# Finer spacing of the split right-hand operands in SBUF, and a new home for the sample rows' index scores

A Trainium2 kernel in raw Bass, reviewed for correctness before it was run.

## The reference

~~~python
import math
import jax, jax.numpy as jnp
from jax import lax
import numpy as np
D_MODEL = 2048
BATCH = 1
SEQ = 256
DEPTH = 1
DEC_BATCH = 1
DEC_SEQ = 32
PAST_LEN = 128
CHUNK = 64
HEAD_DIM = 64
H_A = 12
KV_A = 4
H_IDX = 8
D_IDX = 64
TOPK_MAX = 256
H_B = 10
KV_B = 2
WINDOW = 128
B_PREV = WINDOW // CHUNK
H_C = 10
C_PREV = 8
C_REACH = C_PREV * CHUNK
C_MAX_REL = 256
D_MIX = (H_A + H_B + H_C) * HEAD_DIM
D_FF = 5504
N_BUCKETS = 32
T5_MAX_DIST = 1024
EPS = 1e-6
NEG = -1e30
ATTN_SCALE = HEAD_DIM ** -0.5
IDX_SCALE = (H_IDX * D_IDX) ** -0.5
SPLIT_WIDTHS = (H_A * HEAD_DIM, KV_A * HEAD_DIM, KV_A * HEAD_DIM, H_IDX * D_IDX, D_IDX, H_IDX,
                H_B * HEAD_DIM, KV_B * HEAD_DIM, KV_B * HEAD_DIM,
                H_C * HEAD_DIM, H_C * HEAD_DIM, H_C * HEAD_DIM)
D_IN = sum(SPLIT_WIDTHS)
kernel_name = 'hybrid_streaming_encoder_step'
def rmsnorm(x, g):
    xf = x.astype(jnp.float32)
    y = xf * lax.rsqrt(jnp.mean(xf * xf, axis=-1, keepdims=True) + EPS)
    return (y * g.astype(jnp.float32)).astype(x.dtype)
def swiglu_ffn(x, g, w_gate, w_up, w_down):
    h = rmsnorm(x, g)
    return (jax.nn.silu(h @ w_gate) * (h @ w_up)) @ w_down
def t5_bucket(rel):
    nb = N_BUCKETS // 2
    max_exact = nb // 2
    n = jnp.abs(rel)
    nf = jnp.maximum(n, max_exact).astype(jnp.float32)
    large = max_exact + (jnp.log(nf / max_exact) / math.log(T5_MAX_DIST / max_exact)
                         * (nb - max_exact)).astype(jnp.int32)
    large = jnp.minimum(large, nb - 1)
    return jnp.where(rel > 0, nb, 0) + jnp.where(n < max_exact, n, large)
def t5_bias(rel, table):
    return jnp.moveaxis(table[t5_bucket(rel)], -1, 0)
def clip_bias(rel, table):
    return jnp.moveaxis(table[jnp.clip(rel, -C_MAX_REL, C_MAX_REL) + C_MAX_REL], -1, 0)
def band_rel(n_prev):
    i = jnp.arange(CHUNK)[:, None]
    j = jnp.arange((n_prev + 1) * CHUNK)[None, :]
    return j - n_prev * CHUNK - i
def project(h, w_in, qk_g):
    B, T, _ = h.shape
    z = h @ w_in
    offs = np.cumsum(SPLIT_WIDTHS)[:-1].tolist()
    qa, ka, va, qi, ki, wi, qb, kb, vb, qc, kc, vc = jnp.split(z, offs, axis=-1)
    heads = lambda t, n: t.reshape(B, T, n, HEAD_DIM)
    qa = rmsnorm(heads(qa, H_A), qk_g[0])
    ka = rmsnorm(heads(ka, KV_A), qk_g[1])
    va = heads(va, KV_A)
    qi = qi.reshape(B, T, H_IDX, D_IDX)
    qb = rmsnorm(heads(qb, H_B), qk_g[2])
    kb = rmsnorm(heads(kb, KV_B), qk_g[3])
    vb = heads(vb, KV_B)
    qc = rmsnorm(heads(qc, H_C), qk_g[4])
    kc = rmsnorm(heads(kc, H_C), qk_g[5])
    vc = heads(vc, H_C)
    return qa, ka, va, qi, ki, wi, qb, kb, vb, qc, kc, vc
def attend(q, k, v, bias, mask, sinks):
    B, T, H, _ = q.shape
    KVH = k.shape[2]
    G = H // KVH
    qg = q.reshape(B, T, KVH, G, HEAD_DIM)
    s = jnp.einsum('btkgd,blkd->bkgtl', qg, k).astype(jnp.float32) * ATTN_SCALE
    s = s + bias.astype(jnp.float32).reshape(KVH, G, T, -1)
    if mask is not None:
        s = jnp.where(mask, s, NEG)
    if sinks is None:
        p = jax.nn.softmax(s, axis=-1)
    else:
        sk = sinks.astype(jnp.float32).reshape(KVH, G, 1, 1)
        m = jnp.maximum(jnp.max(s, axis=-1, keepdims=True), sk)
        e = jnp.exp(s - m)
        p = e / (jnp.sum(e, axis=-1, keepdims=True) + jnp.exp(sk - m))
    o = jnp.einsum('bkgtl,blkd->btkgd', p.astype(v.dtype), v)
    return o.reshape(B, T, H, HEAD_DIM)
def band_attention(q, k, v, n_prev, bias, sinks):
    B, S, H, _ = q.shape
    NC = S // CHUNK
    band = (n_prev + 1) * CHUNK
    pad = n_prev * CHUNK
    kp = jnp.pad(k, ((0, 0), (pad, 0), (0, 0), (0, 0)))
    vp = jnp.pad(v, ((0, 0), (pad, 0), (0, 0), (0, 0)))
    qc = jnp.moveaxis(q.reshape(B, NC, CHUNK, H, HEAD_DIM), 1, 0)
    def one(args):
        c, qb = args
        kb = lax.dynamic_slice_in_dim(kp, c * CHUNK, band, axis=1)
        vb = lax.dynamic_slice_in_dim(vp, c * CHUNK, band, axis=1)
        valid = jnp.arange(band) >= pad - c * CHUNK
        return attend(qb, kb, vb, bias, valid[None, None, None, None, :], sinks)
    out = lax.map(one, (jnp.arange(NC), qc))
    return jnp.moveaxis(out, 0, 1).reshape(B, S, H, HEAD_DIM)
def index_scores(qi, ki, wi):
    s = jax.nn.relu(jnp.einsum('bthd,bsd->bths', qi, ki).astype(jnp.float32))
    return jnp.einsum('bths,bth->bts', s, wi.astype(jnp.float32)) * IDX_SCALE
def sparse_attend(q, k, v, idx, valid, qpos, t5_a):
    B, T, H, _ = q.shape
    G = H // KV_A
    gather = jax.vmap(lambda rows, ii: rows[ii])
    ks = gather(k, idx)
    vs = gather(v, idx)
    qg = q.reshape(B, T, KV_A, G, HEAD_DIM)
    bias = t5_a[t5_bucket(idx - qpos[:, None])]
    bias = bias.reshape(B, T, -1, KV_A, G).transpose(0, 3, 4, 1, 2).astype(jnp.float32)
    s = jnp.einsum('btkgd,btnkd->bkgtn', qg, ks).astype(jnp.float32) * ATTN_SCALE + bias
    s = jnp.where(valid[:, None, None], s, NEG)
    p = jax.nn.softmax(s, axis=-1)
    o = jnp.einsum('bkgtn,btnkd->btkgd', p.astype(v.dtype), vs)
    return o.reshape(B, T, H, HEAD_DIM)
def dsa_prompt(qa, ka, va, qi, ki, wi, t5_a):
    B, S = qa.shape[:2]
    NB = S // CHUNK
    k_sel = min(TOPK_MAX, S // 4)
    kpos = jnp.arange(S)
    to_blocks = lambda t: jnp.moveaxis(t.reshape((B, NB, CHUNK) + t.shape[2:]), 1, 0)
    def one(args):
        c, qb, qib, wib = args
        qpos = c * CHUNK + jnp.arange(CHUNK)
        vis_end = (c + 1) * CHUNK
        sc = jnp.where(kpos < vis_end, index_scores(qib, ki, wib), NEG)
        _, idx = lax.top_k(sc, k_sel)
        return sparse_attend(qb, ka, va, idx, idx < vis_end, qpos, t5_a)
    out = lax.map(one, (jnp.arange(NB), to_blocks(qa), to_blocks(qi), to_blocks(wi)))
    return jnp.moveaxis(out, 0, 1).reshape(B, S, H_A, HEAD_DIM)
def dsa_sample(qa, ka, va, qi, ki, wi, t5_a, past_len):
    T = qa.shape[1]
    k_sel = min(TOPK_MAX, ka.shape[1] // 4)
    _, idx = lax.top_k(index_scores(qi, ki, wi), k_sel)
    valid = jnp.ones(idx.shape, dtype=bool)
    return sparse_attend(qa, ka, va, idx, valid, past_len + jnp.arange(T), t5_a)
def mixer_prompt(h, w_in, w_out, qk_g, sinks, c_table, t5_table):
    B, S, _ = h.shape
    qa, ka, va, qi, ki, wi, qb, kb, vb, qc, kc, vc = project(h, w_in, qk_g)
    oa = dsa_prompt(qa, ka, va, qi, ki, wi, t5_table[:, :H_A])
    ob = band_attention(qb, kb, vb, B_PREV, t5_bias(band_rel(B_PREV), t5_table[:, H_A:]), sinks)
    oc = band_attention(qc, kc, vc, C_PREV, clip_bias(band_rel(C_PREV), c_table), None)
    o = jnp.concatenate([oa.reshape(B, S, -1), ob.reshape(B, S, -1), oc.reshape(B, S, -1)], axis=-1) @ w_out
    state = (ka, va, ki, kb[:, -WINDOW:], vb[:, -WINDOW:], kc[:, -C_REACH:], vc[:, -C_REACH:])
    return o, state
def mixer_sample(h, c_ak, c_av, c_aki, c_bk, c_bv, c_ck, c_cv, w_in, w_out, qk_g, sinks, c_table, t5_table):
    B, T, _ = h.shape
    past_len = c_ak.shape[1]
    qa, ka, va, qi, ki, wi, qb, kb, vb, qc, kc, vc = project(h, w_in, qk_g)
    ka_all = jnp.concatenate([c_ak, ka], axis=1)
    va_all = jnp.concatenate([c_av, va], axis=1)
    ki_all = jnp.concatenate([c_aki, ki], axis=1)
    oa = dsa_sample(qa, ka_all, va_all, qi, ki_all, wi, t5_table[:, :H_A], past_len)
    n_b = c_bk.shape[1]
    kb_all = jnp.concatenate([c_bk, kb], axis=1)
    vb_all = jnp.concatenate([c_bv, vb], axis=1)
    rel_b = jnp.arange(n_b + T)[None, :] - n_b - jnp.arange(T)[:, None]
    ob = attend(qb, kb_all, vb_all, t5_bias(rel_b, t5_table[:, H_A:]), None, sinks)
    n_c = c_ck.shape[1]
    kc_all = jnp.concatenate([c_ck, kc], axis=1)
    vc_all = jnp.concatenate([c_cv, vc], axis=1)
    rel_c = jnp.arange(n_c + T)[None, :] - n_c - jnp.arange(T)[:, None]
    oc = attend(qc, kc_all, vc_all, clip_bias(rel_c, c_table), None, None)
    o = jnp.concatenate([oa.reshape(B, T, -1), ob.reshape(B, T, -1), oc.reshape(B, T, -1)], axis=-1) @ w_out
    state = (ka, va, ki, kb_all[:, -n_b:], vb_all[:, -n_b:], kc_all[:, -n_c:], vc_all[:, -n_c:])
    return o, state
def setup_inputs(seed: int = 0) -> dict:
    key = jax.random.key(seed)
    ks = jax.random.split(key, 20)
    nrm = lambda k, shape, s: jax.random.normal(k, shape, jnp.float32) * s
    n_b = min(WINDOW, PAST_LEN)
    n_c = min(C_REACH, PAST_LEN)
    return {
        'x_prompt': nrm(ks[0], (BATCH, SEQ, D_MODEL), 1.0),
        'x_sample': nrm(ks[1], (DEC_BATCH, DEC_SEQ, D_MODEL), 1.0),
        'cache_a_k': nrm(ks[2], (DEPTH, DEC_BATCH, PAST_LEN, KV_A, HEAD_DIM), 1.0),
        'cache_a_v': nrm(ks[3], (DEPTH, DEC_BATCH, PAST_LEN, KV_A, HEAD_DIM), 1.0),
        'cache_a_kidx': nrm(ks[4], (DEPTH, DEC_BATCH, PAST_LEN, D_IDX), 1.0),
        'cache_b_k': nrm(ks[5], (DEPTH, DEC_BATCH, n_b, KV_B, HEAD_DIM), 1.0),
        'cache_b_v': nrm(ks[6], (DEPTH, DEC_BATCH, n_b, KV_B, HEAD_DIM), 1.0),
        'cache_c_k': nrm(ks[7], (DEPTH, DEC_BATCH, n_c, H_C, HEAD_DIM), 1.0),
        'cache_c_v': nrm(ks[8], (DEPTH, DEC_BATCH, n_c, H_C, HEAD_DIM), 1.0),
        'w_in': nrm(ks[9], (DEPTH, D_MODEL, D_IN), D_MODEL ** -0.5),
        'w_out': nrm(ks[10], (DEPTH, D_MIX, D_MODEL), D_MIX ** -0.5),
        'qk_norm': 1.0 + nrm(ks[11], (DEPTH, 6, HEAD_DIM), 0.01),
        'sinks': nrm(ks[12], (DEPTH, H_B), 0.5),
        'c_rel_bias': nrm(ks[13], (DEPTH, 2 * C_MAX_REL + 1, H_C), 0.1),
        't5_rel_bias': nrm(ks[14], (N_BUCKETS, H_A + H_B), 0.1),
        'norm_gains': 1.0 + nrm(ks[15], (DEPTH, 3, D_MODEL), 0.01),
        'w_ffn_gate': nrm(ks[16], (DEPTH, 2, D_MODEL, D_FF), D_MODEL ** -0.5),
        'w_ffn_up': nrm(ks[17], (DEPTH, 2, D_MODEL, D_FF), D_MODEL ** -0.5),
        'w_ffn_down': nrm(ks[18], (DEPTH, 2, D_FF, D_MODEL), D_FF ** -0.5),
    }
def reference(x_prompt, x_sample, cache_a_k, cache_a_v, cache_a_kidx, cache_b_k, cache_b_v, cache_c_k, cache_c_v,
              w_in, w_out, qk_norm, sinks, c_rel_bias, t5_rel_bias, norm_gains, w_ffn_gate, w_ffn_up, w_ffn_down):
    xp = x_prompt
    xs = x_sample
    p_states = []
    s_states = []
    for l in range(DEPTH):
        lw = (w_in[l], w_out[l], qk_norm[l], sinks[l], c_rel_bias[l], t5_rel_bias)
        ffn1 = (norm_gains[l, 0], w_ffn_gate[l, 0], w_ffn_up[l, 0], w_ffn_down[l, 0])
        ffn2 = (norm_gains[l, 2], w_ffn_gate[l, 1], w_ffn_up[l, 1], w_ffn_down[l, 1])
        xp = xp + 0.5 * swiglu_ffn(xp, *ffn1)
        xs = xs + 0.5 * swiglu_ffn(xs, *ffn1)
        op, sp = mixer_prompt(rmsnorm(xp, norm_gains[l, 1]), *lw)
        os_, ss = mixer_sample(rmsnorm(xs, norm_gains[l, 1]), cache_a_k[l], cache_a_v[l], cache_a_kidx[l],
                               cache_b_k[l], cache_b_v[l], cache_c_k[l], cache_c_v[l], *lw)
        xp = xp + op
        xs = xs + os_
        xp = xp + 0.5 * swiglu_ffn(xp, *ffn2)
        xs = xs + 0.5 * swiglu_ffn(xs, *ffn2)
        p_states.append(sp)
        s_states.append(ss)
    p_ak, p_av, p_aki, p_bk, p_bv, p_ck, p_cv = [jnp.stack(t, axis=0) for t in zip(*p_states)]
    s_ak, s_av, s_aki, s_bk, s_bv, s_ck, s_cv = [jnp.stack(t, axis=0) for t in zip(*s_states)]
    return (xp, xs, p_ak, p_av, p_aki, p_bk, p_bv, p_ck, p_cv, s_ak, s_av, s_aki, s_bk, s_bv, s_ck, s_cv)
_drawn_inputs = setup_inputs
def setup_inputs(seed=0):
    import zlib
    import numpy as np
    out = dict(_drawn_inputs(seed))
    spreads = {}
    factors = {'qk_norm': 5.254, 'sinks': 8.0, 'c_rel_bias': 7.729, 't5_rel_bias': 4.903}
    for name, (base, spread) in spreads.items():
        noise = np.random.default_rng([zlib.crc32(name.encode()), seed]).standard_normal(out[name].shape)
        drawn = base * np.exp(spread * noise) if base else spread * noise
        out[name] = __import__('jax').numpy.asarray(drawn.astype(out[name].dtype))
    for name, factor in factors.items():
        out[name] = (out[name] * factor).astype(out[name].dtype)
    return out
~~~

## The kernel before

This version passed the check below.

Parts that the change does not touch are left out, as marked.

~~~python
from contextlib import ExitStack
import numpy as np
import concourse.bass as bass
from concourse import mybir
ALU = mybir.AluOpType
ACT = mybir.ActivationFunctionType
AX_X = mybir.AxisListType.X
F32 = mybir.dt.float32
F32R = mybir.dt.float32r
P = 128
HD = 64
CHUNK = 64
H_A, KV_A, H_IDX, H_B, KV_B, H_C = 12, 4, 8, 10, 2, 10
T5_BUCKETS, T5_MAX_DIST, C_MAX_REL = 32, 1024, 256
EPS = 1e-6
NEG = -1e30
TAKEN = -3e38
ATTN_SCALE = HD ** -0.5
IDX_SCALE = (H_IDX * HD) ** -0.5
VEC = 3 * P
def t5_onehot():
    nb = T5_BUCKETS // 2
    exact = nb // 2
    rel = 127 - np.arange(VEC)
    n = np.abs(rel)
    nf = np.maximum(n, exact).astype(np.float32)
    large = exact + (np.log(nf / np.float32(exact)) / np.float32(np.log(T5_MAX_DIST / exact))
                     * np.float32(nb - exact)).astype(np.int32)
    bucket = np.where(rel > 0, nb, 0) + np.where(n < exact, n, np.minimum(large, nb - 1))
    return (np.arange(T5_BUCKETS)[:, None] == bucket[None, :]).astype(np.float32)
def in_columns():
    widths = (H_A, KV_A, KV_A, H_IDX, 1, H_IDX / HD, H_B, KV_B, KV_B, H_C, H_C, H_C)
    starts = [0]
    for w in widths:
        starts.append(starts[-1] + int(w * HD))
    qa, ka, va, qi, ki, wi, qb, kb, vb, qc, kc, vc, end = starts
    def whole(start):
        return np.arange(start, start + P)
    def heads(a, b):
        return np.concatenate([np.arange(a, a + HD), np.arange(b, b + HD)])
    strips = [whole(qi + i * P) for i in range(4)] + [whole(ki)] + [whole(ka + i * P) for i in range(4)] + [whole(kb), whole(vb)]
    for i in range(5):
        strips += [whole(kc + i * P), whole(qc + i * P), heads(qb + i * HD, qb + (5 + i) * HD), whole(vc + i * P)]
    for i in range(3):
        strips += [heads(qa + (s * 6 + i) * HD, qa + (s * 6 + 3 + i) * HD) for s in range(2)]
    return np.concatenate(strips)
def out_rows():
    pairs = [(6 * g + i, 6 * g + 3 + i) for g in range(2) for i in range(3)]
    pairs += [(H_A + i, H_A + 5 + i) for i in range(5)]
    pairs += [(H_A + H_B + 2 * i, H_A + H_B + 2 * i + 1) for i in range(5)]
    return np.concatenate([np.arange(h * HD, (h + 1) * HD) for pair in pairs for h in pair])
def in_strips(w):
    k, n = w.shape
    return w.reshape(k // P, P, n // P, P).transpose(2, 1, 0, 3).reshape(n, k // P, P)
class Phase:
    def __init__(self, name, strips, tiles, n0, ld0, **more):
        self.name, self.strips, self.tiles, self.n0, self.ld0 = name, strips, tiles, n0, ld0
        self.more = more
def plan_phases(d_tiles, f_tiles):
    phases, n, ld = [], 0, 0
    thirds = [f_tiles - 2 * (f_tiles // 3), f_tiles // 3, f_tiles // 3]
    def add(name, strips, tiles, **more):
        nonlocal n, ld
        phases.append(Phase(name, strips, tiles, n, 0 if name == "wo" else ld, **more))
        n += strips
        ld += 0 if name == "wo" else strips
    for ffn in range(2):
        f0 = 0
        for t, size in enumerate(thirds):
            add("up", 2 * size, d_tiles, ffn=ffn, f0=f0, size=size, first=t == 0)
            add("down", d_tiles, size, ffn=ffn, f0=f0, size=size, last=t == 2)
            f0 += size
        if ffn == 0:
            add("prep", 11, d_tiles)
            add("cb", 20, d_tiles)
            add("a", 6, d_tiles)
            add("wo", d_tiles, 16)
    for a, b in zip(phases, phases[1:]):
        a.next = b
    phases[-1].next = None
    return phases
def encoder_step(nc, x, cak, cav, caki, cbk, cbv, cck, ccv, w_in, w_out, qk_norm, sinks, c_bias, t5_bias,
                 w_gate, w_up, w_down, onehot,
                 yt, pak, pav, paki, pbk, pbv, pck, pcv, sak, sav, saki, sbk, sbv, sck, scv):
    T_P, T_S = pav.shape[2], sav.shape[2]
    D = w_out.shape[0]
    PAST = cav.shape[2]
    D_FF = w_gate.shape[1]
    NT = T_P + T_S
    DT, FT = D // P, D_FF // P
    assert T_P == 2 * P and T_S == 32 and PAST == P and w_out.shape[1:] == (16, P)
    assert cbv.shape[2] == P and ccv.shape[2] == P
    C_ROW = c_bias.shape[1]
    K_P, K_S = T_P // 4, (PAST + T_S) // 4
    phases = plan_phases(DT, FT)
    thirds = [p.more["size"] for p in phases if p.name == "up"][:3]
    ctx = ExitStack()
    with ctx:
        def sb(name, shape, dt=F32, scope=ctx):
            return scope.enter_context(nc.sbuf_tensor(name, shape, dt))
        def sem(name):
            return ctx.enter_context(nc.semaphore(name))
        x_room = sb("gains_and_x", [P, 3 * DT + DT * NT])
        g_cols = x_room[:, 0:3 * DT]
        xT = x_room[:, 3 * DT:3 * DT + DT * NT].rearrange("p (k n) -> p k n", n=NT)
        def right_sides(name, tiles, scope=ctx, tail=0):
            room = sb(name, [P, 2 * tiles * TILE + tail], F32R, scope)
            spread = room[:, PAD:PAD + 2 * tiles * TILE].rearrange("p (t a b) -> p t a b", a=NT // BLOCK, b=APART)[:, :, :, 0:BLOCK]
            return spread[:, 0:tiles], spread[:, tiles:2 * tiles], room
        def blocks(row):
            return row.rearrange("p (a b) -> p a b", b=BLOCK)
        BLOCK, APART, TILE, PAD = 72, 80, 320, 24
        h_hi, h_lo, _ = right_sides("h_hi_and_lo", DT, tail=64)
        raw = [sb(f"raw{s}", [P, 16, P]) for s in range(2)]
        w_hi = [sb(f"w_hi{s}", [P, 16, P], F32R) for s in range(2)]
        w_lo = [sb(f"w_lo{s}", [P, 16, P], F32R) for s in range(2)]
        with ExitStack() as scope:
            below_second = sb("below_second", [P, 2, NT], F32, scope)
            raw_second = [sb(f"raw_second{s}", [P, 16, P], F32, scope) for s in range(2)]
        with ExitStack() as ffn_scope:
            gu_hi, gu_lo, gu_room = right_sides("gu_hi_and_lo", thirds[0], ffn_scope, tail=PAD)
        o_hi, o_lo, o_room = right_sides("o_hi_and_lo", 16, tail=PAD)
        ident = sb("ident", [P, P])
        mean_d = sb("mean_d", [P, P])
        mean_hd = sb("mean_hd", [P, P])
        mean_hd2 = sb("mean_hd2", [P, 2])
        eps = sb("eps", [P, 1])
        qk_cols = sb("qk_cols", [P, 6])
        sink_rows = sb("sink_rows", [P, 2, 5])
        neg_sinks = sb("neg_sinks", [P, 2, 5])
        rstd = sb("rstd", [P, NT])
        table_first = sb("table_first", [P, 3])
        warm = gu_room[:, 0:512]
        KEYS = T_P + PAST + T_S
        kt_a = sb("kt_a", [P, 2, KEYS])
        kt_b = sb("kt_b", [P, KEYS])
        kt_i = sb("kt_i", [P, KEYS])
        kc_cache = sb("kc_cache", [P, 5, P])
        v_a = sb("v_a", [P, 4, 2 * P])
        v_b = sb("v_b", [P, 4, P])
        WIDE = T_P + P
        z_v_wide = sb("z_v", [P, WIDE])
        q_wide = [sb(f"q_n{s}", [P, WIDE]) for s in range(2)]
        with ExitStack() as scope:
            x_sq = sb("x_sq", [P, DT, NT], F32, scope)
        with ExitStack() as scope:
            g_act = sb("g_act", [P, NT], F32, scope)
            g_sig = sb("g_sig", [P, NT], F32, scope)
            u_act = sb("u_act", [P, NT], F32, scope)
            gu = sb("gu", [P, NT], F32, scope)
            y_t = [sb(f"y_t{s}", [P, NT], F32, scope) for s in range(2)]
        z_prep = sb("z_prep", [P, 10, NT])
        z_q = [sb(f"z_q{s}", [P, NT]) for s in range(2)]
        z_k = sb("z_k", [P, NT])
        z_v = z_v_wide[:, 0:NT]
        zw = z_v[HD:HD + H_IDX, :]
        q_n = [q[:, 0:NT] for q in q_wide]
        sq = sb("sq", [P, NT])
        sq_room = z_prep[:, 4:8, :].rearrange("p k n -> p (k n)")
        sq_wide = [sq_room[:, at:at + WIDE] for at in (0, NT, NT + WIDE)]
        sq_set = [t[:, 0:NT] for t in sq_wide]
        key_hi, key_lo = (o_room[:, t * TILE + PAD:t * TILE + PAD + NT] for t in (5, 16 + 5))
        sqx = sq
        sd_x = z_k
        sd = sb("sd", [P, NT + 12])
        rinv = sb("rinv", [P, NT])
        v_c = sb("v_c", [P, 4, P])
        kt_c = sb("kt_c", [P, KEYS])
        sumsq = kt_c[:, 0:NT]
        with ExitStack() as scope:
            t5_rows = sb("t5_rows", [T5_BUCKETS, H_A + H_B], F32, scope)
            hot = sb("hot", [T5_BUCKETS, VEC], F32, scope)
        s_buf = [sb(f"s_buf{s}", [P, 2, T_P]) for s in range(2)]
        s_buf += [z_prep[:, 0:2, 0:T_P], z_prep[:, 2:4, 0:T_P]]
        p_t = [sb(f"p_t{r}", [P, 4, P]) for r in range(3)]
        vec_t5 = p_t[1][0:H_A + H_B, 0:VEC // P, :].rearrange("p k n -> p (k n)")
        first_rows = p_t[0][:, 0:3, :].rearrange("p k n -> p (k n)")
        bias_rev = [sb(f"bias_rev{s}", [P, 2, T_P]) for s in range(2)]
        idx_acc = [first_rows[:, 0:2 * P], first_rows[:, 2 * P:3 * P], sb("idx_acc2", [P, PAST + T_S])]
        a_mask = [sb(f"a_mask{r}", [P, n]) for r, n in enumerate((2 * P, P, PAST + T_S))]
        nmax = [sb(f"nmax{s}", [P, 2]) for s in range(2)]
        snk = [sb(f"snk{s}", [P, 2]) for s in range(2)]
        esnk = [sb(f"esnk{s}", [P, 2]) for s in range(2)]
        esum = [sb(f"esum{s}", [P, 2]) for s in range(2)]
        einv = [sb(f"einv{s}", [P, 2]) for s in range(2)]
        q_scale = sb("q_scale", [P, 12])
        w_tok = sb("w_tok", [P, 3, H_IDX])
        top8 = sb("top8", [P, 8])
        psum = [ctx.enter_context(nc.psum_tensor(f"bank{b}", [P, 512], F32)) for b in range(8)]
        bank_w = psum[0:2]
        bank_s = psum[2:4]
        bank_t = psum[4:6]
        bank_o = psum[6]
        bank_m = psum[7]
        vec_dram = nc.dram_tensor("bias_vectors", (H_A + H_B, VEC), F32, kind="Internal").ap()
        ld = [sem("strip_loaded0"), sem("strip_loaded1")]
        ld_wo = [sem("wo_strip_loaded0"), sem("wo_strip_loaded1")]
        ld_half = [sem("wo_half_strip_loaded0"), sem("wo_half_strip_loaded1")]
        hi_rdy = sem("w_hi_ready")
        lo_rdy = sem("w_lo_ready")
        used = sem("strip_multiplied")
        evac = sem("product_read")
        part_used = sem("wo_strip_half_multiplied")
        x_in = [sem(f"x_piece_loaded{c}") for c in range(5)]
        t5_in = sem("t5_table_and_places_loaded")
        small_in = sem("small_inputs_loaded")
        cache_in = sem("key_caches_loaded")
        vcache_in = sem("v_cache_loaded")
        pool_built = sem("pool_constants_cleared")
        consts = sem("constants_built")
        pads_rdy = sem("unused_rows_and_columns_cleared")
        t5_done = sem("t5_vectors_multiplied")
        t5_rdy = sem("t5_vectors_copied")
        vec_out = sem("bias_vectors_stored")
        first_in = [sem(f"first_pair_piece_loaded{i}") for i in range(9)]
        first_hi = sem("first_pair_piece_hi_ready")
        first_lo = sem("first_pair_piece_lo_ready")
        second_hi = sem("second_pair_first_quarter_hi_ready")
        second_lo = sem("second_pair_first_quarter_lo_ready")
        second_in = [sem("second_pair_strip_loaded0"), sem("second_pair_strip_loaded1")]
        warm_rdy = sem("warm_tile_set")
        x_sq_rdy = sem("first_x_squares_ready")
        sqx_rdy = sem("x_squares_ready")
        acc_rdy = sem("x_squares_summed")
        hhi_rdy = sem("h_hi_ready")
        hlo_rdy = sem("h_lo_ready")
        rstd_rdy = sem("x_rstd_ready")
        sig_rdy = sem("silu_ready")
        gu_rdy = sem("gated_ready")
        guh_rdy = sem("gated_hi_ready")
        gul_rdy = sem("gated_lo_ready")
        m_done = sem("misc_bank_written")
        m_free = sem("misc_bank_read")
        sq_rdy = sem("squares_ready")
        rinv_rdy = sem("inverse_norm_ready")
        qk_rdy = sem("key_tile_normalized")
        set_sq = sem("set_squares_ready")
        key_sq = sem("key_squares_and_upper_part_ready")
        kinv_rdy = sem("key_inverse_norm_ready")
        scale_rdy = sem("query_scales_ready")
        qn_rdy = sem("queries_placed")
        qk_done = sem("scores_done")
        s_add = sem("scores_biased")
        mx_raw = sem("sink_max_step")
        sum_sunk = sem("sink_added")
        mx_rdy = sem("neg_max_ready")
        e_rdy = sem("exponentials_ready")
        r_rdy = sem("inverse_sums_ready")
        p_rdy = sem("probabilities_ready")
        t_done = sem("probabilities_transposed")
        c_done = sem("transposed_copied")
        pv_done = sem("unit_output_done")
        ohi_rdy = sem("output_hi_ready")
        olo_rdy = sem("output_lo_ready")
        bias_ld = [sem("bias_loaded0"), sem("bias_loaded1")]
        bias_rdy = sem("bias_ready")
        window_msk = sem("bias_window_masked")
        kc_rdy = sem("c_key_cache_placed")
        vc_ld = sem("c_value_cache_loaded")
        v_out = sem("v_rows_stored")
        k_out = sem("keys_stored")
        misc_out = sem("cache_tails_stored")
        iq_done = sem("index_products_done")
        irelu = sem("index_relu_done")
        iacc = sem("index_scores_summed")
        mask_rdy = sem("selection_ready")
        y_out = [sem("y_stored0"), sem("y_stored1")]
        y_half = sem("last_y_first_rows_ready")
        pe_passed = sem("narrow_product_begins")
        pool_passed = sem("pool_passed_wait")
        dve_link = sem("vector_step")
        block = ctx.enter_context(nc.Block())
        FIRST = [(0, slice(0, 2)), (0, slice(2, 4)), (1, slice(0, 4)), (0, slice(4, 8)), (1, slice(4, 8)),
                 (0, slice(8, 12)), (0, slice(12, 16)), (1, slice(8, 12)), (1, slice(12, 16))]
        def x_piece(i):
            return [at for at, (s, _) in enumerate(FIRST) if s == 0].index(i)
        def first_no(i):
            return sum(k.stop < DT for _, k in FIRST[:i + 1])
        def early_bank(n):
            return psum[2 + n] if isinstance(n, int) and n < 4 else None
        TOK = [slice(P, 2 * P), slice(0, P), slice(T_P, NT)]
        FULL = [slice(P, 2 * P), slice(0, P), slice(T_P, WIDE)]
        ROWS = [P, P, T_S]
        NKEY = [T_P, P, PAST + T_S]
        KEY0 = [0, 0, T_P]
        CONSTS = 2
        PADS = 7
        IN_STRIP = {"prep": 0, "cb": 11, "a": 31}
        def strip_no(ph, j, s):
            return j * 2 + (ph.n0 + s)
        def buf(ph, s):
            return (ph.n0 + s) % 2
        def raw_tile(ph, j, s):
            n = strip_no(ph, j, s)
            return raw_second[s] if isinstance(n, int) and n in (2, 3) else raw[buf(ph, s)]
        def strip_landed(eng, ph, j, s):
            n = strip_no(ph, j, s)
            if isinstance(n, int) and n in (2, 3):
                eng.wait_ge(second_in[s], 32)
                return
            eng.wait_ge(ld[buf(ph, s)], j * 32 + ((ph.ld0 + s) // 2 * 32 - 32))
        def half_tiles(ph, half):
            return (slice(0, 8), slice(8, ph.tiles))[half ^ (ph.name == "wo")]
        def following(ph, j, s):
            if ph.name == "prep" and j * 2 + s == ph.strips - 1:
                return ph.next, 0, 0
            if s == 0:
                return ph, j, 1
            if isinstance(j, int) and j == ph.strips // 2 - 1 and ph.name != "prep":
                return (ph.next, 0, 0) if ph.next else None
            return ph, j + 1, 0
        def bodies(eng, ph, body, peel_first=False, strips=2):
            count = ph.strips // strips
            start = int(peel_first)
            for j in range(start):
                body(j)
            with eng.Fori(start, count - 1) as i:
                body(i)
            body(count - 1)
        idx_units = [(r, t) for r in range(3) for t in range(4)]
        PREP_ITEMS = {
            5: [("w",), ("i", 0), ("i", 1)],
            6: [("i", 2), ("i", 3)],
            7: [("n", "ka0"), ("i", 4), ("t", 0, 0, 1)],
            8: [("n", "ka1"), ("k", "ki"), ("i", 5), ("i", 6)],
            9: [("v", "va0"), ("k", "ka0"), ("i", 7), ("i", 8), ("t", 0, 1, 4)],
            10: [("v", "va1"), ("k", "ka1"), ("i", 9), ("i", 10), ("t", 0, 4, 7)],
            11: [("n", "kb"), ("v", "vb"), ("i", 11)],
            12: [("k", "kb"), ("t", 0, 7, 8), ("t", 1, 0, 3)],
            13: [("t", 1, 3, 8)],
            14: [("s",), ("t", 2, 0, 2)],
        }
        misc_no, norm_no, kout_no, vout_no = {}, {}, {}, {}
        at = 1 + 1
        for step in range(5, 15):
            for it in PREP_ITEMS[step]:
                if it[0] in "nvws":
                    misc_no[it] = at
                    at += 1
                if it[0] == "n":
                    norm_no[it] = len(norm_no)
                if it[0] == "k":
                    kout_no[it] = len(kout_no)
                if it[0] == "v":
                    vout_no[it] = len(vout_no)
        PREP_MISC = range(1 + 1, at)
        def misc_bank(m):
            return bank_o if isinstance(m, int) and m in PREP_MISC and m % 2 == 0 else bank_m
        KEY_NORMS = len(norm_no)
        MISC_CB, MISC_CB0 = 2, at
        MISC_A0 = MISC_CB0 + 4 * MISC_CB
        MISC_A1 = MISC_A0 + 2
        MISC_END = MISC_A1 + 2 * 2 + 1
        VOUT_PREP, KOUT_PREP = len(vout_no), len(kout_no)
        def norm_source(name):
            kt, z, g = {"ka0": (kt_a[:, 0, :], z_prep[:, 0, :], 1), "ka1": (kt_a[:, 1, :], z_prep[:, 1, :], 1),
                        "kb": (kt_b[:, :], z_prep[:, 8, :], 3), "kc": (kt_c[:, :], z_k[:, :], 5)}[name]
            return z, g, [(kt[:, 0:T_P], slice(0, T_P), slice(0, P)), (kt[:, T_P + PAST:KEYS], slice(T_P, NT), slice(0, P))]
        def scale_no(kind, b, p):
            return b + 1 if kind == "cb" else b * 2 + (p - 4)
        PAIR_TILE = {"c": 11, "b": 6}
        phase = {p.name: p for p in phases if p.name not in ("up", "down")}
        def set_squares(b, which):
            return b * 3 + (which + 1)
        def cb_splits(ph, i):
            ahead = [(ph, i * 2 + 1, 0), (ph, i * 2 + 1, 1)]
            return ahead + [(ph, i * 2 + 2, s) if not isinstance(i, int) or i < 4 else (ph.next, 0, s) for s in range(2)]
        RUN0 = 4 * 6
        def run_scored(v):
            return (2 * v, 2 * v + 1) if 0 <= v < 12 else ()
        def run_outputs(v):
            group, part = divmod(v - 2, 3)
            return [group * 6 + u for u in ((0, 1), (2,), (3, 4, 5))[part]] if v >= 2 else []
        def run_sums(v):
            if v < 2 or v % 3 == 1 or v > 9:
                return None
            p = 1 if v % 3 == 0 else 0
            body = 4 + v // 3 if p else 5 + v // 3
            return MISC_A0 + 1 + (body - 5) * 2 + p, body, p
# ... lines 380 to 398 left out
        def _(sp):
# ... lines 400 to 419 left out
            for ph in phases:
                if ph.name in ("up", "down"):
                    first = 1 if ph.n0 == 0 else 0
                    if first:
# ... lines 424 to 432 left out
                        sp.dma_start(sink_rows[:, :, :].rearrange("p a b -> p (a b)"), bass.AP(sinks.tensor, 0, [[0, P], [1, H_B]])).then_inc(small_in, 16)
                        sp.dma_start(kt_a[:, :, T_P:T_P + PAST], cak.rearrange("(t p) k -> p t k", p=P)).then_inc(cache_in, 16)
                        for c in range(2):
                            sp.dma_start(kt_i[c * HD:(c + 1) * HD, T_P:T_P + PAST], caki).then_inc(cache_in, 16)
                        sp.dma_start(kt_b[:, T_P:T_P + PAST], cbk).then_inc(cache_in, 16)
                        sp.dma_start(kc_cache[:, :, :], cck.rearrange("(t p) k -> p t k", p=P)).then_inc(cache_in, 16)
                        sp.dma_start(v_a[:, 2, :], cav[0, 0].rearrange("t h d -> t (h d)")).then_inc(vcache_in, 16)
# ... lines 440 to 471 left out
        def _(pe):
# ... lines 473 to 522 left out
            def set_sums(m, squares_done, keys, pairs):
# ... lines 524 to 532 left out
                mm.then_inc(m_done, 1)
            def turn_rows(m, tile, width=T_S):
                misc_begin(m)
                for t in range(2):
# ... lines 537 to 550 left out
            def turn_p(U, r, b, slot):
# ... lines 552 to 557 left out
                for c in range(2):
# ... lines 559 to 562 left out
                    else:
                        pe.transpose(bank_t[b][:, c * P:c * P + m], s_buf[slot][0:m, c, 0:P], ident[0:m, 0:m])
                        mm = pe.transpose(bank_t[b][0:T_S, (2 + c) * P:(2 + c) * P + m], s_buf[slot][0:m, c, P:P + T_S],
                                          ident[0:m, 0:m])
                mm.then_inc(t_done, 1)
            def out_v(U, r, pr, v):
# ... lines 569 to 573 left out
                if r < 2:
                    nk = NKEY[r] // P
                    for kc in range(nk):
                        for c in range(2):
                            mm = pe.matmul(out[c], v[:, kc, cols[c]], p_t[r][:, c * nk + kc, :], start=(kc == 0), stop=(kc == nk - 1))
                else:
                    for c in range(2):
                        pe.matmul(out[c], v[:, 2, cols[c]], p_t[r][:, c, 0:T_S], start=True, stop=False)
                    for c in range(2):
                        mm = pe.matmul(out[c], v[:, 3, cols[c]], p_t[r][:, 2 + c, 0:T_S], start=False, stop=True)
                mm.then_inc(pv_done, 1)
            def attention(body, turn, piece, sums):
# ... lines 586 to 824 left out
        def v_place(name):
            if name == "vb":
                cols = slice(0, P)
                flat = lambda t: t[0, 0].rearrange("t h d -> t (h d)")
                return v_b, cols, flat(pbv), flat(sbv)[P - T_S:P], 1
            t = int(name[2])
            cols = slice(t * P, (t + 1) * P)
            flat = lambda x: x[0, 0].rearrange("t h d -> t (h d)")[:, cols]
            return v_a, cols, flat(pav), flat(sav), 0
        def k_place(name):
            if name == "ki":
                return kt_i[0:HD, :], paki, saki, 0
            if name == "kb":
                return kt_b, pbk, sbk[:, P - T_S:P], P
            t = int(name[2])
            rows = slice(t * P, (t + 1) * P)
            return kt_a[:, t, :], pak[rows, :], sak[rows, :], 0
        @block.scalar
        def _(act):
# ... lines 844 to 872 left out
            def h_tile(index, j):
                H = j + DT * index
# ... lines 875 to 893 left out
            def set_deviation(m, b, keys, pairs):
# ... lines 895 to 906 left out
                c0, c1 = NT + 8 + 2 * pairs[0], NT + 8 + 2 * pairs[-1] + 2
                act.activation(sd[0:T_S, c0:c1], misc_bank(m)[0:T_S, c0:c1], ACT.Sqrt, bias=eps[0:T_S, :]).then_inc(m_free, 1)
            def place_v(m, v, cols):
                act.wait_ge(m_done, m + 1)
                act.activation(v[:, 0:2, cols], misc_bank(m)[:, 0:2 * P].rearrange("p (t c) -> p t c", t=2), ACT.Copy)
                act.activation(v[0:T_S, 3, cols], misc_bank(m)[0:T_S, 2 * P:3 * P], ACT.Copy).then_inc(m_free, 1)
            def exps(U, u, sink, sign=1.0):
                b, r = u % 2, u % 3
# ... lines 915 to 922 left out
            def copy_t(U, u, turned=None):
# ... lines 924 to 928 left out
                if r < 2:
                    k = 4 - 2 * r
                    a = act.activation(p_t[r][:, 0:k, :], pt[:, 0:k, :], ACT.Copy)
                else:
                    act.activation(p_t[r][:, 0:2, 0:T_S], pt[:, 0:2, 0:T_S], ACT.Copy)
                    a = act.activation(p_t[r][0:T_S, 2:4, 0:T_S], pt[0:T_S, 2:4, 0:T_S], ACT.Copy)
                a.then_inc(c_done, 1)
            def out_hi(U, p, tile):
                act.wait_ge(pv_done, U + (3 * p + 3))
                act.activation(o_hi[:, tile, :, :], blocks(bank_o[:, 0:NT]), ACT.Copy).then_inc(ohi_rdy, 1)
            def prep_items(step):
                for it in PREP_ITEMS.get(step, []):
# ... lines 941 to 949 left out
                    elif it[0] == "w":
                        act.wait_ge(m_done, misc_no[it] + 1)
                        act.activation(w_tok[:, 0:2, :], misc_bank(misc_no[it])[:, 0:2 * H_IDX].rearrange("p (t c) -> p t c", t=2), ACT.Copy)
                        act.activation(w_tok[0:T_S, 2, :], misc_bank(misc_no[it])[0:T_S, 2 * H_IDX:3 * H_IDX], ACT.Copy).then_inc(m_free, 1)
                    elif it[0] == "i":
                        u = it[1]
# ... lines 956 to 963 left out
            def attention_pairs(body, turn, splits, tiles, sums):
                U = body * 6
# ... lines 966 to 1033 left out
            for ph in phases:
                if ph.name == "up":
                    F0 = sum(p.more["size"] for p in phases[:phases.index(ph)] if p.name == "up")
                    def body(j, ph=ph, F0=F0):
                        F = j + F0
# ... lines 1039 to 1123 left out
        def _(dve):
# ... lines 1125 to 1145 left out
            def h_tile(index, j):
                H = j + DT * index
# ... lines 1148 to 1173 left out
            def set_inverses(m, b, keys, pairs):
# ... lines 1175 to 1177 left out
                c0, c1 = 8 + 2 * pairs[0], 8 + 2 * pairs[-1] + 2
                dve.reciprocal(q_scale[0:T_S, c0:c1], sd[0:T_S, NT + c0:NT + c1]).then_inc(scale_rdy, 1)
                if keys:
                    dve.reciprocal(rinv[:, :], sd[:, 0:NT]).then_inc(kinv_rdy, 1)
# ... lines 1182 to 1189 left out
            def smax(kind, body, u):
                U = body * 6
# ... lines 1192 to 1308 left out
            def prep_items(step):
                for it in PREP_ITEMS.get(step, []):
# ... lines 1311 to 1314 left out
                    elif it[0] == "i":
# ... lines 1316 to 1321 left out
                        for c in range(2):
                            w = w_tok[0:m, [1, 0, 2][r], 2 * t + c:2 * t + c + 1]
                            acc = idx_acc[r][0:m, :]
                            if t == 0 and c == 0:
                                ins = dve.tensor_scalar(acc, s_buf[u % 2][0:m, c, 0:n], w, None, ALU.mult)
# ... lines 1327 to 1332 left out
            def top_keys(r, first, last):
                m, n, rounds = ROWS[r], NKEY[r], (K_P if r < 2 else K_S) // 8
                acc = idx_acc[r][0:m, :]
                if first == 0:
                    dve.wait_ge(iacc, 8 * (r + 1))
                    link(dve.tensor_scalar(acc, acc, IDX_SCALE, None, ALU.mult))
                    if r < 2:
                        link(dve.memset(idx_acc[r][0:CHUNK, n - CHUNK:n], NEG))
                for _ in range(first, last):
                    link(dve.max(top8[0:m, :], acc))
# ... lines 1343 to 1385 left out
            for ph in phases:
                if ph.name == "up":
                    F0 = sum(p.more["size"] for p in phases[:phases.index(ph)] if p.name == "up")
                    def body(j, ph=ph, F0=F0):
                        F = j + F0
# ... lines 1391 to 1474 left out
                elif ph.name == "prep":
# ... lines 1476 to 1489 left out
                    for copy in range(2):
                        for cols, first in ((slice(0, T_P), 0), (slice(T_P, NT), T_P + PAST)):
                            dst = kt_i[copy * HD:(copy + 1) * HD, first:first + cols.stop - cols.start]
                            ins = read(n, b, dst, rows=slice(0, HD), cols=cols)
# ... lines 1494 to 1530 left out
        def _(pool):
# ... lines 1532 to 1535 left out
            pool.wait_ge(consts, 1)
            for pad in (z_v_wide[:, NT:WIDE], q_wide[0][:, NT:WIDE], q_wide[1][:, NT:WIDE], p_t[2][:, 2:4, 0:T_S],
                        v_a[:, 3, :], v_b[:, 3, :], v_c[:, 3, :]):
                pool.memset(pad, 0.0).then_inc(pads_rdy, 1)
# ... lines 1540 to 1542 left out
            for src, dst in ((cbv, sbv), (ccv, scv)):
                pool.dma_start(dst[0, 0, 0:P - T_S], src[0, 0, T_S:P]).then_inc(misc_out, 16)
            for src, dst in ((cbk, sbk), (cck, sck)):
                pool.dma_start(dst[:, 0:P - T_S], src[:, T_S:P]).then_inc(misc_out, 16)
            pool.wait_ge(cache_in, 16 * 5)
            pool.wait_ge(small_in, 16 * 3)
# ... lines 1549 to 1571 left out
            def place_c_cache(i):
                pool.tensor_copy(kt_c[:, T_P:T_P + PAST], kc_cache[:, i, :]).then_inc(kc_rdy, 1)
                pool.wait_ge(kc_rdy, i + 1)
                settled()
# ... lines 1576 to 1604 left out
            def store_v(m, v, cols, prompt, sample, first):
                pool.wait_ge(m_free, m + 1)
                settled()
                pool.dma_start(prompt.rearrange("(t p) c -> p t c", p=P), v[:, first:2, cols]).then_inc(v_out, 16)
                pool.dma_start(sample, v[0:T_S, 3, cols]).then_inc(v_out, 16)
            def store_k(kt, prompt, sample, first):
                pool.dma_start(prompt, kt[:, first:T_P]).then_inc(k_out, 16)
                pool.dma_start(sample, kt[:, T_P + PAST:KEYS]).then_inc(k_out, 16)
            flat = lambda x: x[0, 0].rearrange("t h d -> t (h d)")
            def store_c(m, i):
                cols = bass.ds(i * P, P)
                store_v(m, v_c, slice(0, P), flat(pcv)[:, cols], flat(scv)[P - T_S:P, cols], 0)
                pool.wait_ge(qk_rdy, i + (KEY_NORMS + 1))
                settled()
                store_k(kt_c, pck[cols, :], sck[cols, P - T_S:P], 0)
            prep = next(p for p in phases if p.name == "prep")
            pool.wait_ge(evac, prep.n0 + 1)
# ... lines 1622 to 1673 left out
_INS = ["x_prompt", "x_sample", "cache_a_k", "cache_a_v", "cache_a_kidx", "cache_b_k", "cache_b_v", "cache_c_k", "cache_c_v",
        "w_in", "w_out", "qk_norm", "sinks", "c_rel_bias", "t5_rel_bias", "norm_gains", "w_ffn_gate", "w_ffn_up", "w_ffn_down"]
def kernel(**inputs):
# ... lines 1677 to 1680 left out
    def add_input(name, a):
        a = np.ascontiguousarray(a)
        arrays[f"in_{name}"] = a
        args.append(nc.dram_tensor(f"in_{name}", a.shape, mybir.dt.from_np(a.dtype), kind="ExternalInput").ap())
# ... lines 1685 to 1709 left out
    args.append(nc.dram_tensor("out_y", (width, seq + dec), F32, kind="ExternalOutput").ap())
    for i, (t, h, d) in enumerate(outs):
        args.append(nc.dram_tensor(f"out_{i}", (h * d, t) if i in keys else (depth, batch, t, h, d), F32, kind="ExternalOutput").ap())
# ... lines 1713 to 1722 left out
~~~

## The change

The 288 token columns of each right-hand tile are now stored as eight runs of 36 floats at a pitch of 40, instead of four runs of 72 at a pitch of 80. The first run starts 40 floats into the room. The tile pitch stays at 320, so all tile addressing that goes through `right_sides` and `blocks` follows from the constants. The larger lead-in costs some SBUF, so the index-score accumulator of the sample rows gives up its own tensor. It lives in the first 160 columns of `p_t[1]`, which is idle until attention begins, just as the two prompt accumulators already live in `p_t[0]`.

~~~diff
--- before.py
+++ after.py
@@ -108,9 +108,9 @@
             spread = room[:, PAD:PAD + 2 * tiles * TILE].rearrange("p (t a b) -> p t a b", a=NT // BLOCK, b=APART)[:, :, :, 0:BLOCK]
             return spread[:, 0:tiles], spread[:, tiles:2 * tiles], room
         def blocks(row):
             return row.rearrange("p (a b) -> p a b", b=BLOCK)
-        BLOCK, APART, TILE, PAD = 72, 80, 320, 24
+        BLOCK, APART, TILE, PAD = 36, 40, 320, 40
         h_hi, h_lo, _ = right_sides("h_hi_and_lo", DT, tail=64)
         raw = [sb(f"raw{s}", [P, 16, P]) for s in range(2)]
         w_hi = [sb(f"w_hi{s}", [P, 16, P], F32R) for s in range(2)]
         w_lo = [sb(f"w_lo{s}", [P, 16, P], F32R) for s in range(2)]
@@ -173,11 +173,12 @@
         s_buf = [sb(f"s_buf{s}", [P, 2, T_P]) for s in range(2)]
         s_buf += [z_prep[:, 0:2, 0:T_P], z_prep[:, 2:4, 0:T_P]]
         p_t = [sb(f"p_t{r}", [P, 4, P]) for r in range(3)]
         vec_t5 = p_t[1][0:H_A + H_B, 0:VEC // P, :].rearrange("p k n -> p (k n)")
+        third_rows = p_t[1][:, 0:2, :].rearrange("p k n -> p (k n)")
         first_rows = p_t[0][:, 0:3, :].rearrange("p k n -> p (k n)")
         bias_rev = [sb(f"bias_rev{s}", [P, 2, T_P]) for s in range(2)]
-        idx_acc = [first_rows[:, 0:2 * P], first_rows[:, 2 * P:3 * P], sb("idx_acc2", [P, PAST + T_S])]
+        idx_acc = [first_rows[:, 0:2 * P], first_rows[:, 2 * P:3 * P], third_rows[:, 0:PAST + T_S]]
         a_mask = [sb(f"a_mask{r}", [P, n]) for r, n in enumerate((2 * P, P, PAST + T_S))]
         nmax = [sb(f"nmax{s}", [P, 2]) for s in range(2)]
         snk = [sb(f"snk{s}", [P, 2]) for s in range(2)]
         esnk = [sb(f"esnk{s}", [P, 2]) for s in range(2)]
~~~

## The check

The check is the build for the chip, then a run in the instruction-level simulator with its race detector on. The run must end, and the outputs must be finite and agree with the reference within bounds. The ways it can end:

A. it passes
B. a data race: two accesses to the same memory (SBUF, PSUM or DRAM) that nothing orders, a PSUM bank conflict among them
C. a semaphore race: a wait that different increments can meet, or an increment or clear that is not ordered with a wait and can change what the wait sees
D. deadlock or hang: instructions wait on each other for ever, whether the build finds the cycle, the simulator stops, or the run times out
E. NaN or inf turns up in an output or on the way
F. wrong values: finite, but they differ from the reference by more than the check allows
G. a read of memory that was never written or still holds another tile's data, or an access out of bounds
H. the build refuses the kernel: no space, an operand or instruction that the hardware rules do not allow, or a check of the builder such as low-precision accumulation
I. the chip stops the program with an error

## The review, before the run

**Geometry of the right-hand tiles.** NT = 256 + 32 = 288. `a=NT // BLOCK` is 8, and 8 × 40 = 320 = `TILE`, so `(t a b)` still divides exactly. The last run ends at 7·40 + 36 = 316, inside its tile. `blocks` uses the same `BLOCK`, so sources have shape [P, 8, 36] as destinations do. The number of dimensions is unchanged, only the counts differ. The 4-float gaps are outside the sliced pattern and are never read through it.

**Bounds.** `spread` ends at `PAD + 2 * tiles * TILE`. The h room has tail 64 ≥ 40, and the gu and o rooms have `tail=PAD`, so all three fit.

**Rooms that share an address.** `raw_second` starts 2·288 = 576 floats above the common base of gu and o.
- `gu_hi` tile 0 now covers 40..356, still below 576.
- Tile 1 covers 360..676 and crosses into `raw_second[0]`. The old tile 1 (344..656) did too, and it is produced only from strips 2 and 3.
- `gu_lo` starts at 15·320 + 40 = 4840, above 576 + 4096 = 4672.
- gu needs 9640 floats, below o's 10280. `warm` ends at 512 as before.

**`key_hi` and `key_lo`.** They start at 5·320 + 40 = 1640 and 21·320 + 40 = 6760, and are contiguous for 288. Tile 6 starts at 1960, so they stay inside tile 5 of hi and lo. Both follow `PAD`.

**Space and alignment.** Since gu's room is released before o is allocated, o's growth is 16 floats. The removed `idx_acc2` returns 160. The shift of 64 bytes keeps 32-byte alignment, and the later released scopes move as a whole.

**`idx_acc[2]` on `p_t[1]`: shape and padding.** `third_rows` is 256 wide and 160 columns are used, on rows 0..31. The first product (`t == 0 and c == 0`) writes the accumulator before it is read. The pool's clearing touches `p_t[2][:, 2:4, 0:T_S]`, not `p_t[1]`. For r = 1, `copy_t` rewrites all of `p_t[1][:, 0:2, :]` (k = 2) before `out_v` reads it. No stale index score can reach a product.

**Doubt 1: `vec_t5`.** It occupies `p_t[1][0:22, 0:3, :]` and is the source of the DMA counted by `vec_out`. The vector engine now overwrites it at index unit 8, in prep step 9. Formerly the first overwrite was `copy_t` of attention unit 1. The Trainium skill's DMA page says only the full completion count orders a transfer, so a chain from a `vec_out` wait to step 9 is needed. That wait is not visible. If it precedes work that feeds the mixer norm or early prep, the chain exists. If it sits only before a bias load in cb, the read and write are unordered. The vectors are ready long before prep and the bias buffers are free then, so an early wait is the likelier layout.

**Doubt 2: lifetime.** K_S = 160 // 4 = 40, so r = 2 needs 5 rounds. `("t", 2, 0, 2)` in step 14 does two, and the remaining three are issued in unseen code. They must end before unit 1's `copy_t`. If they follow step 14 before the attention loop, the order is closed: vector queue, `p_rdy`, PE transposes, `t_done`, ACT copy. If they were left to the last peeled cb body, `p_t[1]` would already be overwritten. `idx_acc[0]` and `idx_acc[1]` in `p_t[0]` already rely on the first pattern.

**Semaphores.** No increment or wait changes, and the mask and index counts are the same. A new deadlock or semaphore race has no source in the diff.

**Numerics.** The operands and the order of products are the same.

**Least trusted place:** `third_rows[:, 0:PAST + T_S]` laid over `vec_t5`, and the three late rounds for r = 2. A smaller doubt is an unseen line that indexes the block dimension with literals meant for four blocks.

Chances: A 56%, B 24%, C 2%, D 1%, E 2%, F 9%, G 2%, H 3%, I 1%.

Forecast: A.

## The result

The version failed with a data race.

~~~text
RaceCondition: Single-core race (core 0)
WRITE(p_t1) without proper synchronization with prior op READ(p_t1) that updates bias_vectors_stored to 16, but this WRITE only waited on bias_vectors_stored >= 0. The prior op is SDMA packets on SWDGE queue 0 (qPoolDynamic) engines 0,1,2,3,4,5,6,7,8,9,10 (#4 on engine 0).
Prior Instruction I-10400 :  PL DMACopy wait:S[t5_vectors_copied]>=1 out=[dt.float32@bias_vectors_set:[[384, 22], [1, 384]]] in=[dt.float32@p_t1_set:[[512, 22], [1, 384]]] queue=qPoolDynamic mode=Copy oob_is_err=True cce_op=AluOpType.bypass single_packet=False ant_dge_precooked=False  update:S[bias_vectors_stored]+=16
Current Instruction I-8504 : DVE TensorScalarPtr wait:S[index_relu_done]>=9 out=[dt.float32@p_t1_set:[[512, 32], [1, 160]]] in=[dt.float32@s_buf0_set:[[512, 32], [1, 160]], dt.float32@w_tok_set+16:[[24, 32], [1, 1]]] op0=AluOpType.mult reverse0=False op1=AluOpType.bypass reverse1=False apply_transpose=False is_tensor_scalar_addr=False is_scalar_tensor_tensor=False is_tensor_tensor_scan=False negate_second_output=False  update:S[index_scores_summed]++1
~~~

## The repair

A later version passed the same check. Against the failing version:

~~~diff
--- before.py
+++ after.py
@@ -104,19 +104,20 @@
         g_cols = x_room[:, 0:3 * DT]
         xT = x_room[:, 3 * DT:3 * DT + DT * NT].rearrange("p (k n) -> p k n", n=NT)
         def right_sides(name, tiles, scope=ctx, tail=0):
             room = sb(name, [P, 2 * tiles * TILE + tail], F32R, scope)
             spread = room[:, PAD:PAD + 2 * tiles * TILE].rearrange("p (t a b) -> p t a b", a=NT // BLOCK, b=APART)[:, :, :, 0:BLOCK]
             return spread[:, 0:tiles], spread[:, tiles:2 * tiles], room
         def blocks(row):
             return row.rearrange("p (a b) -> p a b", b=BLOCK)
         BLOCK, APART, TILE, PAD = 36, 40, 320, 40
-        h_hi, h_lo, _ = right_sides("h_hi_and_lo", DT, tail=64)
+        h_hi, h_lo, _ = right_sides("h_hi_and_lo", DT, tail=PAD)
+        w_tok = sb("w_tok", [P, 3, H_IDX])
         raw = [sb(f"raw{s}", [P, 16, P]) for s in range(2)]
         w_hi = [sb(f"w_hi{s}", [P, 16, P], F32R) for s in range(2)]
         w_lo = [sb(f"w_lo{s}", [P, 16, P], F32R) for s in range(2)]
         with ExitStack() as scope:
             below_second = sb("below_second", [P, 2, NT], F32, scope)
             raw_second = [sb(f"raw_second{s}", [P, 16, P], F32, scope) for s in range(2)]
         with ExitStack() as ffn_scope:
             gu_hi, gu_lo, gu_room = right_sides("gu_hi_and_lo", thirds[0], ffn_scope, tail=PAD)
         o_hi, o_lo, o_room = right_sides("o_hi_and_lo", 16, tail=PAD)
@@ -168,30 +169,28 @@
         kt_c = sb("kt_c", [P, KEYS])
         sumsq = kt_c[:, 0:NT]
         with ExitStack() as scope:
             t5_rows = sb("t5_rows", [T5_BUCKETS, H_A + H_B], F32, scope)
             hot = sb("hot", [T5_BUCKETS, VEC], F32, scope)
         s_buf = [sb(f"s_buf{s}", [P, 2, T_P]) for s in range(2)]
         s_buf += [z_prep[:, 0:2, 0:T_P], z_prep[:, 2:4, 0:T_P]]
         p_t = [sb(f"p_t{r}", [P, 4, P]) for r in range(3)]
         vec_t5 = p_t[1][0:H_A + H_B, 0:VEC // P, :].rearrange("p k n -> p (k n)")
-        third_rows = p_t[1][:, 0:2, :].rearrange("p k n -> p (k n)")
         first_rows = p_t[0][:, 0:3, :].rearrange("p k n -> p (k n)")
         bias_rev = [sb(f"bias_rev{s}", [P, 2, T_P]) for s in range(2)]
-        idx_acc = [first_rows[:, 0:2 * P], first_rows[:, 2 * P:3 * P], third_rows[:, 0:PAST + T_S]]
+        idx_acc = [first_rows[:, 0:2 * P], first_rows[:, 2 * P:3 * P], sb("idx_acc2", [P, PAST + T_S])]
         a_mask = [sb(f"a_mask{r}", [P, n]) for r, n in enumerate((2 * P, P, PAST + T_S))]
         nmax = [sb(f"nmax{s}", [P, 2]) for s in range(2)]
         snk = [sb(f"snk{s}", [P, 2]) for s in range(2)]
         esnk = [sb(f"esnk{s}", [P, 2]) for s in range(2)]
         esum = [sb(f"esum{s}", [P, 2]) for s in range(2)]
         einv = [sb(f"einv{s}", [P, 2]) for s in range(2)]
         q_scale = sb("q_scale", [P, 12])
-        w_tok = sb("w_tok", [P, 3, H_IDX])
         top8 = sb("top8", [P, 8])
         psum = [ctx.enter_context(nc.psum_tensor(f"bank{b}", [P, 512], F32)) for b in range(8)]
         bank_w = psum[0:2]
         bank_s = psum[2:4]
         bank_t = psum[4:6]
         bank_o = psum[6]
         bank_m = psum[7]
         vec_dram = nc.dram_tensor("bias_vectors", (H_A + H_B, VEC), F32, kind="Internal").ap()
         ld = [sem("strip_loaded0"), sem("strip_loaded1")]
~~~

## Which parts matter

Each of these was run through the same check:

- only the part of the repair at lines 113 to 113 (from `h_hi, h_lo, _ = right_sides("h_hi_and_lo", DT, tail=64)`) of the failing version: was refused by the build ("ValueError: Tensor name 'w_tok' already used (TensorDebugInfo(tensor_name='w_tok', format='NHC', shape=VecI64([128, 3, 8]))) /   line 1715, in kernel: encoder_step(nc, *args) /   line 189, in encoder_step: w_tok = sb("w_tok", [P, 3, H_IDX])")
- only the part of the repair at lines 177 to 180 (from `third_rows = p_t[1][:, 0:2, :].rearrange("p k n -> p (k n)")`) of the failing version: was refused by the build ("AssertionError: ran out of SBUF while allocating tensor w_tok (dt.float32[128, 3, 8]); need 96B, have 80B (base=229264, top=229344) /   line 1713, in kernel: encoder_step(nc, *args) /   line 187, in encoder_step: w_tok = sb("w_tok", [P, 3, H_IDX])")
- the repair without its part at lines 177 to 180 (from `third_rows = p_t[1][:, 0:2, :].rearrange("p k n -> p (k n)")`) of the failing version: failed with a data race, as before
- the repair without its part at lines 188 to 188 (from `w_tok = sb("w_tok", [P, 3, H_IDX])`) of the failing version: was refused by the build ("ValueError: Tensor name 'w_tok' already used (TensorDebugInfo(tensor_name='w_tok', format='NHC', shape=VecI64([128, 3, 8]))) /   line 1714, in kernel: encoder_step(nc, *args) /   line 188, in encoder_step: w_tok = sb("w_tok", [P, 3, H_IDX])")

## Why

**The fault.** These two lines put two uses on the same bytes:

`vec_t5 = p_t[1][0:H_A + H_B, 0:VEC // P, :].rearrange("p k n -> p (k n)")`

`third_rows = p_t[1][:, 0:2, :].rearrange("p k n -> p (k n)")`, with `third_rows[:, 0:PAST + T_S]` as `idx_acc[2]`.

`vec_t5` is rows 0 to 21 and columns 0 to 383 of `p_t[1]`. Its reader is the Pool DMA I-10400, with source `[[512, 22], [1, 384]]` and completion on `bias_vectors_stored`. The new accumulator is rows 0 to 31 and columns 0 to 159. They overlap in 22 rows of 160 floats.

**The order of events.** `idx_units` runs over r and then t in four steps, so unit 8 is (2, 0). `PREP_ITEMS` places `("i", 8)` in step 9. For t = 0 and c = 0 the vector engine executes `ins = dve.tensor_scalar(acc, s_buf[u % 2][0:m, c, 0:n], w, None, ALU.mult)`. That is I-8504: it writes `[[512, 32], [1, 160]]`, reads `s_buf0`, takes its scalar at `w_tok_set+16`, and waits on `index_relu_done` ≥ 9.

No chain of waits carries `bias_vectors_stored` to the vector engine by then. The message states that as "only waited on bias_vectors_stored >= 0". The index products come from projected queries and from projected and cached index keys, not from the stored bias vectors, so their data does not need that store.

Before the change, the next overwriter of `p_t[1]` in the printed code was `copy_t` in attention. That version passed, so that write was ordered. Probably the order ran through the bias loads and the biased scores, but those waits are in lines left out.

**The repair.** The part at lines 177 to 180 gives `idx_acc[2]` its own `sb("idx_acc2", [P, PAST + T_S])` again. The runs decide this: the repair without that part "failed with a data race, as before". It is a cure and not a silencing, since index scoring no longer writes `p_t[1]` at all.

**The other lines pay for space.** With only the 177 to 180 part, the build runs out at `w_tok`: "need 96B, have 80B". The later `top8` adds 32 B, so at least 128 B are wanted and at least 48 B are short. Cutting the h room's tail from 64 to `PAD` = 40 floats frees 24 floats, or 96 B.

`w_tok` is 3 × 8 floats, also 96 B. Moved directly behind `h_hi`, it fills exactly the trimmed space, so by size `raw` starts where it did. The deletion at line 188 is the other half of that move; without it `w_tok` is declared twice, as the "already used" refusals show. None of these lines touches the race.

`BLOCK, APART, TILE, PAD = 36, 40, 320, 40` stays in the passing version and is not at fault.

**Not settled.** The runs do not separate the tail cut from the move of `w_tok`. By arithmetic the tail cut alone would free enough (not run). A vector-engine wait on `vec_out` for 16 before unit 8 would order this pair and keep the overlay (not run). Whether the last three selection rounds for r = 2 end before `copy_t` reuses `p_t[1]` was never reached. How late the DMA actually reads is also not shown.

## On a chip

The hazard is real on a chip: if the DMA were still reading when index unit 8 is summed, index products would be stored among the T5 bias vectors and attention would use wrong biases without an error. The Trainium skill's DMA page ("DMA: Bandwidth & Descriptors") lets only the full completion semaphore tell that a transfer is done. Nothing shown says whether the DMA would in fact be that late.

## The review in hindsight

Doubt 1 named the exact pair: the `vec_out` DMA reading `vec_t5`, and the vector engine's write at unit 8 in step 9. It named the cause and still chose A, with 24% on B.

The step that went wrong is "The vectors are ready long before prep and the bias buffers are free then, so an early wait is the likelier layout." Being ready earlier is time, not order. An early wait by the engine that loads the biases also orders nothing for the vector engine until that engine waits on something that follows it.

The printed code leaned the other way. Whoever reads `vec_dram` needs `vec_out`, and that data feeds the attention bias. The index path through `iq_done`, `irelu` and `iacc` uses no bias. The review's own line "No increment or wait changes" should have weighed more: the first overwrite moved from attention to step 9, onto another engine, and no wait came with it.

The comparison with `p_t[0]` in Doubt 2 covers lifetime only, because `vec_t5` lies in `p_t[1]`. The geometry and space checks were sound.

## What to carry to other kernels

When a buffer is overlaid on another to save space, list every earlier reader of those bytes, DMA sources included. For each, name the semaphore wait or explicit drain by which the new writer's engine knows that the read is complete. If the overlay moves the first overwrite earlier or to another engine and the change adds no wait, an order that came through later data may no longer cover it. That the transfer was issued long before is not an order; look for its full completion count, carried to the writer.
